# Reordering of the kernel's opening phase: first loads, first input norm, first projection groups

A Trainium2 kernel in raw Bass, reviewed for correctness before it was run.

## The reference

~~~python
import math
import jax
import jax.numpy as jnp
from jax import lax
import numpy as np
D_MODEL = 1024
BATCH = 1
SEQ = 1024
DEPTH = 2
N_META = 16
HEAD_DIM = 128
HA = 4
HB = 4
DA = HA * HEAD_DIM
DB = HB * HEAD_DIM
CONV_WIDTH = 4
CHUNK = 64
Q_BLOCK = 128
W_IN_COLS = 4 * DA + 2 * HA + 3 * DB
SSM_WIDTH = D_MODEL
GROUP = 16
N_GROUPS = SSM_WIDTH // GROUP
STATE = 64
D_FF = int(math.ceil(8 * D_MODEL / 3 / 256)) * 256
N_EVEN = (DEPTH + 1) // 2
N_ODD = DEPTH // 2
EPS = 1e-6
kernel_name = "hybrid_deltanet_stickbreak_s5_trunk"
def rms_norm(x, w):
    xf = x.astype(jnp.float32)
    y = xf * lax.rsqrt(jnp.mean(xf * xf, axis=-1, keepdims=True) + EPS)
    return (y * w.astype(jnp.float32)).astype(x.dtype)
def gated_rms_norm(o, z, w):
    of = o.astype(jnp.float32)
    y = of * lax.rsqrt(jnp.mean(of * of, axis=-1, keepdims=True) + EPS) * w.astype(jnp.float32)
    return (y * jax.nn.silu(z.astype(jnp.float32))).astype(z.dtype)
def l2_normalize(t):
    return t * lax.rsqrt(jnp.sum(t * t, axis=-1, keepdims=True) + EPS)
def pad_seq(t, front, back):
    return jnp.pad(t, [(0, 0), (front, back)] + [(0, 0)] * (t.ndim - 2))
def causal_depthwise_conv(x, w):
    k_len = w.shape[0]
    return lax.conv_general_dilated(
        x, w[:, None, :], window_strides=(1,), padding=[(k_len - 1, 0)],
        dimension_numbers=("NWC", "WIO", "NWC"), feature_group_count=x.shape[-1])
def gated_delta_rule_chunked(q, k, v, g, beta):
    bsz, seq_len, n_h, dk = q.shape
    dv = v.shape[-1]
    n_chunks = seq_len // CHUNK
    def chunks(t):
        t = t.reshape((bsz, n_chunks, CHUNK, n_h) + t.shape[3:])
        return jnp.moveaxis(jnp.moveaxis(t, 1, 0), 3, 2)
    qc, kc, vc, gc, bc = chunks(q), chunks(k), chunks(v), chunks(g), chunks(beta)
    G = jnp.cumsum(gc, axis=-1)
    incl = jnp.tril(jnp.ones((CHUNK, CHUNK), dtype=bool))
    strict = jnp.tril(jnp.ones((CHUNK, CHUNK), dtype=bool), -1)
    diff = G[..., :, None] - G[..., None, :]
    decay = jnp.where(incl, jnp.exp(jnp.where(incl, diff, 0.0)), 0.0)
    kb = kc * bc[..., None]
    lower = jnp.where(strict, jnp.einsum("nbhid,nbhjd->nbhij", kb, kc) * decay, 0.0)
    eye = jnp.eye(CHUNK, dtype=lower.dtype)
    rhs = jnp.concatenate([vc * bc[..., None], kb * jnp.exp(G)[..., None]], axis=-1)
    sol = lax.linalg.triangular_solve(lower + eye, rhs, left_side=True, lower=True,
                                      unit_diagonal=True)
    u_c, w_c = sol[..., :dv], sol[..., dv:]
    qk = jnp.where(incl, jnp.einsum("nbhid,nbhjd->nbhij", qc, kc) * decay, 0.0)
    q_dec = qc * jnp.exp(G)[..., None]
    k_dec = kc * jnp.exp(G[..., -1:] - G)[..., None]
    g_last = jnp.exp(G[..., -1])
    def step(S, xs):
        qk_n, qd_n, kd_n, u_n, w_n, gl_n = xs
        v_new = u_n - jnp.einsum("bhck,bhkv->bhcv", w_n, S)
        o = jnp.einsum("bhck,bhkv->bhcv", qd_n, S) + jnp.einsum("bhij,bhjv->bhiv", qk_n, v_new)
        S = S * gl_n[..., None, None] + jnp.einsum("bhck,bhcv->bhkv", kd_n, v_new)
        return S, o
    S0 = jnp.zeros((bsz, n_h, dk, dv), dtype=qc.dtype)
    _, o = lax.scan(step, S0, (qk, q_dec, k_dec, u_c, w_c, g_last))
    o = jnp.moveaxis(jnp.moveaxis(o, 2, 3), 0, 1)
    return o.reshape(bsz, seq_len, n_h, dv)
def stick_breaking_attention(q, k, v):
    bsz, seq_len, n_h, dh = q.shape
    n_blocks = -(-seq_len // Q_BLOCK)
    lp = n_blocks * Q_BLOCK
    q, k, v = pad_seq(q, 0, lp - seq_len), pad_seq(k, 0, lp - seq_len), pad_seq(v, 0, lp - seq_len)
    scale = dh ** -0.5
    key_pos = jnp.arange(lp)
    def block(start):
        qb = lax.dynamic_slice_in_dim(q, start, Q_BLOCK, axis=1)
        z = jnp.einsum("bqhd,bkhd->bhqk", qb, k, preferred_element_type=jnp.float32) * scale
        causal = key_pos[None, :] < (start + jnp.arange(Q_BLOCK))[:, None]
        log_1m = jnp.where(causal, jax.nn.log_sigmoid(-z), 0.0)
        csum = jnp.cumsum(log_1m, axis=-1)
        log_w = jax.nn.log_sigmoid(z) + (csum[..., -1:] - csum)
        w = jnp.where(causal, jnp.exp(log_w), 0.0)
        return jnp.einsum("bhqk,bkhd->bqhd", w.astype(v.dtype), v)
    out = lax.map(block, jnp.arange(n_blocks) * Q_BLOCK)
    out = jnp.moveaxis(out, 0, 1).reshape(bsz, lp, n_h, dh)
    return out[:, :seq_len]
def deltanet_stickbreak_mixer(u, w_in, conv_w, a_log, dt_bias, out_norm, w_out):
    bsz, seq_len, _ = u.shape
    proj = u @ w_in
    qkv_a, z_a, b_a, a_a, qkv_b = jnp.split(
        proj, [3 * DA, 4 * DA, 4 * DA + HA, 4 * DA + 2 * HA], axis=-1)
    qkv_a = jax.nn.silu(causal_depthwise_conv(qkv_a, conv_w)).astype(jnp.float32)
    q_a, k_a, v_a = (t.reshape(bsz, seq_len, HA, HEAD_DIM) for t in jnp.split(qkv_a, 3, axis=-1))
    q_a = l2_normalize(q_a) * HEAD_DIM ** -0.5
    k_a = l2_normalize(k_a)
    beta = jax.nn.sigmoid(b_a.astype(jnp.float32))
    g = -jnp.exp(a_log.astype(jnp.float32)) * jax.nn.softplus(
        a_a.astype(jnp.float32) + dt_bias.astype(jnp.float32))
    front = CHUNK - N_META
    back = (-(seq_len + front)) % CHUNK
    o_a = gated_delta_rule_chunked(pad_seq(q_a, front, back), pad_seq(k_a, front, back),
                                   pad_seq(v_a, front, back), pad_seq(g, front, back),
                                   pad_seq(beta, front, back))[:, front:front + seq_len]
    o_a = gated_rms_norm(o_a, z_a.reshape(bsz, seq_len, HA, HEAD_DIM), out_norm)
    q_b, k_b, v_b = (t.reshape(bsz, seq_len, HB, HEAD_DIM) for t in jnp.split(qkv_b, 3, axis=-1))
    o_b = stick_breaking_attention(q_b, k_b, v_b)
    o = jnp.concatenate([o_a.reshape(bsz, seq_len, DA), o_b.reshape(bsz, seq_len, DB)], axis=-1)
    return o @ w_out
def s5_mixer(u, w_in, lam_re, lam_im, log_step, b_re, b_im, c_re, c_im, d_skip, w_glu):
    bsz, seq_len, _ = u.shape
    h = (u @ w_in).astype(jnp.float32)
    hg = h.reshape(bsz, seq_len, N_GROUPS, GROUP)
    lam_re = lam_re.astype(jnp.float32)
    lam_im = lam_im.astype(jnp.float32)
    dt = jnp.exp(log_step.astype(jnp.float32))[:, None]
    mag = jnp.exp(lam_re * dt)
    a_re = mag * jnp.cos(lam_im * dt)
    a_im = mag * jnp.sin(lam_im * dt)
    den = lam_re * lam_re + lam_im * lam_im
    f_re = ((a_re - 1.0) * lam_re + a_im * lam_im) / den
    f_im = (a_im * lam_re - (a_re - 1.0) * lam_im) / den
    b_re = b_re.astype(jnp.float32)
    b_im = b_im.astype(jnp.float32)
    bb_re = f_re[..., None] * b_re - f_im[..., None] * b_im
    bb_im = f_re[..., None] * b_im + f_im[..., None] * b_re
    bu_re = jnp.einsum("gpc,blgc->lbgp", bb_re, hg)
    bu_im = jnp.einsum("gpc,blgc->lbgp", bb_im, hg)
    a_re_l = jnp.broadcast_to(a_re, (seq_len, 1, N_GROUPS, STATE))
    a_im_l = jnp.broadcast_to(a_im, (seq_len, 1, N_GROUPS, STATE))
    def combine(e1, e2):
        ar1, ai1, br1, bi1 = e1
        ar2, ai2, br2, bi2 = e2
        return (ar1 * ar2 - ai1 * ai2, ar1 * ai2 + ai1 * ar2,
                ar2 * br1 - ai2 * bi1 + br2, ar2 * bi1 + ai2 * br1 + bi2)
    _, _, x_re, x_im = lax.associative_scan(combine, (a_re_l, a_im_l, bu_re, bu_im), axis=0)
    y = (jnp.einsum("gcp,lbgp->blgc", c_re.astype(jnp.float32), x_re)
         - jnp.einsum("gcp,lbgp->blgc", c_im.astype(jnp.float32), x_im))
    y = y.reshape(bsz, seq_len, SSM_WIDTH) + d_skip.astype(jnp.float32) * h
    y = jax.nn.gelu(y).astype(u.dtype)
    val, gate = jnp.split(y @ w_glu, 2, axis=-1)
    return val * jax.nn.sigmoid(gate)
def swiglu_ffn(x, w_gate, w_up, w_down):
    return (jax.nn.silu(x @ w_gate) * (x @ w_up)) @ w_down
def setup_inputs(seed: int = 0) -> dict:
    key = jax.random.key(seed)
    ks = jax.random.split(key, 32)
    f32 = jnp.float32
    def nrm(k, shape, scale):
        return jax.random.normal(k, shape, f32) * scale
    def gain(k, shape):
        return 1.0 + 0.02 * jax.random.normal(k, shape, f32)
    dt = jnp.exp(jax.random.uniform(ks[13], (N_EVEN, HA), f32, math.log(1e-3), math.log(1e-1)))
    lam_im0 = jnp.pi * jnp.arange(STATE, dtype=f32)
    return {
        "x": nrm(ks[0], (BATCH, SEQ, D_MODEL), 1.0),
        "meta_tokens": nrm(ks[1], (N_META, D_MODEL), 1.0),
        "norm_mix_pre": gain(ks[2], (DEPTH, D_MODEL)),
        "norm_mix_post": gain(ks[3], (DEPTH, D_MODEL)),
        "norm_ffn_pre": gain(ks[4], (DEPTH, D_MODEL)),
        "norm_ffn_post": gain(ks[5], (DEPTH, D_MODEL)),
        "ffn_w_gate": nrm(ks[6], (DEPTH, D_MODEL, D_FF), D_MODEL ** -0.5),
        "ffn_w_up": nrm(ks[7], (DEPTH, D_MODEL, D_FF), D_MODEL ** -0.5),
        "ffn_w_down": nrm(ks[8], (DEPTH, D_FF, D_MODEL), D_FF ** -0.5),
        "hyb_w_in": nrm(ks[9], (N_EVEN, D_MODEL, W_IN_COLS), D_MODEL ** -0.5),
        "hyb_conv_w": nrm(ks[10], (N_EVEN, CONV_WIDTH, 3 * DA), CONV_WIDTH ** -0.5),
        "dn_a_log": jnp.log(jax.random.uniform(ks[11], (N_EVEN, HA), f32, 1.0, 16.0)),
        "dn_dt_bias": dt + jnp.log(-jnp.expm1(-dt)),
        "dn_out_norm": gain(ks[12], (N_EVEN, HEAD_DIM)),
        "hyb_w_out": nrm(ks[14], (N_EVEN, DA + DB, D_MODEL), (DA + DB) ** -0.5),
        "ssm_w_in": nrm(ks[15], (N_ODD, D_MODEL, SSM_WIDTH), D_MODEL ** -0.5),
        "ssm_lambda_re": -0.5 + 0.01 * jax.random.normal(ks[16], (N_ODD, N_GROUPS, STATE), f32),
        "ssm_lambda_im": lam_im0 + 0.01 * jax.random.normal(ks[17], (N_ODD, N_GROUPS, STATE), f32),
        "ssm_log_step": jax.random.uniform(ks[18], (N_ODD, N_GROUPS), f32, math.log(1e-3), math.log(1e-1)),
        "ssm_b_re": nrm(ks[19], (N_ODD, N_GROUPS, STATE, GROUP), (2 * GROUP) ** -0.5),
        "ssm_b_im": nrm(ks[20], (N_ODD, N_GROUPS, STATE, GROUP), (2 * GROUP) ** -0.5),
        "ssm_c_re": nrm(ks[21], (N_ODD, N_GROUPS, GROUP, STATE), (2 * STATE) ** -0.5),
        "ssm_c_im": nrm(ks[22], (N_ODD, N_GROUPS, GROUP, STATE), (2 * STATE) ** -0.5),
        "ssm_d": nrm(ks[23], (N_ODD, SSM_WIDTH), 1.0),
        "ssm_w_glu": nrm(ks[24], (N_ODD, SSM_WIDTH, 2 * D_MODEL), SSM_WIDTH ** -0.5),
    }
def reference(x, meta_tokens, norm_mix_pre, norm_mix_post, norm_ffn_pre, norm_ffn_post,
              ffn_w_gate, ffn_w_up, ffn_w_down, hyb_w_in, hyb_conv_w, dn_a_log, dn_dt_bias,
              dn_out_norm, hyb_w_out, ssm_w_in, ssm_lambda_re, ssm_lambda_im, ssm_log_step,
              ssm_b_re, ssm_b_im, ssm_c_re, ssm_c_im, ssm_d, ssm_w_glu):
    bsz = x.shape[0]
    meta = jnp.broadcast_to(meta_tokens[None].astype(x.dtype), (bsz, N_META, x.shape[-1]))
    h = jnp.concatenate([meta, x], axis=1)
    for i in range(DEPTH):
        j = i // 2
        hn = rms_norm(h, norm_mix_pre[i])
        if i % 2 == 0:
            m = deltanet_stickbreak_mixer(hn, hyb_w_in[j], hyb_conv_w[j], dn_a_log[j],
                                          dn_dt_bias[j], dn_out_norm[j], hyb_w_out[j])
        else:
            m = s5_mixer(hn, ssm_w_in[j], ssm_lambda_re[j], ssm_lambda_im[j], ssm_log_step[j],
                         ssm_b_re[j], ssm_b_im[j], ssm_c_re[j], ssm_c_im[j], ssm_d[j], ssm_w_glu[j])
        h = h + rms_norm(m.astype(h.dtype), norm_mix_post[i])
        hn = rms_norm(h, norm_ffn_pre[i])
        f = swiglu_ffn(hn, ffn_w_gate[i], ffn_w_up[i], ffn_w_down[i])
        h = h + rms_norm(f, norm_ffn_post[i])
    return h[:, N_META:]
_drawn_inputs = setup_inputs
def setup_inputs(seed=0):
    import zlib
    import numpy as np
    out = dict(_drawn_inputs(seed))
    spreads = {}
    factors = {'norm_mix_post': 2.724,
     'norm_ffn_post': 3.451,
     'dn_out_norm': 5.081,
     'ssm_lambda_re': 200.0,
     'ssm_lambda_im': 30.296,
     'ssm_log_step': 33.28,
     'ssm_b_re': 41.288,
     'ssm_b_im': 41.872,
     'ssm_c_re': 41.576,
     'ssm_c_im': 41.632}
    for name, (base, spread) in spreads.items():
        noise = np.random.default_rng([zlib.crc32(name.encode()), seed]).standard_normal(out[name].shape)
        drawn = base * np.exp(spread * noise) if base else spread * noise
        out[name] = jnp.asarray(drawn.astype(out[name].dtype))
    for name, factor in factors.items():
        out[name] = (out[name] * factor).astype(out[name].dtype)
    return out
~~~

## The kernel before

This version passed the check below.

Parts that the change does not touch are left out, as marked.

~~~python
from contextlib import ExitStack
import numpy as np
import concourse.bass as bass
from concourse import mybir
F32 = mybir.dt.float32
F32R = mybir.dt.float32r
I32 = mybir.dt.int32
ALU = mybir.AluOpType
ACT = mybir.ActivationFunctionType
P = 128
N_META, SEQ, D = 16, 1024, 1024
T = N_META + SEQ
KT = D // P
HEADS = 4
HD = 128
EPS = 1e-6
D_FF = 2816
PAIRS = D_FF // (2 * P)
CUTS = [(0, 352), (352, 344), (696, 344)]
LATE_CUTS = [(N_META, 352 - N_META), (352, 344), (696, 344)]
CW = 352
BLOCKS = (T + P - 1) // P
TAIL = T - (BLOCKS - 1) * P
T_ROWS = BLOCKS * P
FRONT = T_ROWS - T
DQ, DK, DV, DZ, SQ, SK, SV = 0, 4, 8, 12, 16, 20, 24
N_PROJ = 28
FIRST_FILLED = 20
LEVEL_FILL = {(3, 1): 1, (4, 0): 1, (4, 1): 2, (5, 0): 1, (5, 1): 2, (6, 0): 1, (6, 1): 1, (1, 0): 1,
              (1, 1): 2, (2, 0): 1, (2, 1): 2, (3, 0): 1}
FIRST_BLOCK_FILL = {(1, 0): 2, (1, 1): 1, (2, 0): 1, (2, 1): 1, (3, 0): 1, (3, 1): 1}
LAST_LEVEL_FILL = {(4, 1): 2, (5, 0): 1, (5, 1): 2, (6, 0): 1, (6, 1): 2}
G_CH, STATE, CH = 16, 64, 8
N_GROUPS = D // G_CH
S_PAIRS = N_GROUPS // 2
NJ = T // CH
NY = SEQ // CH
FIRST_Y = NJ - NY
QP = 4
GPT = 8
SLOTS = 6
STREAM = [
# ... lines 43 to 52 left out
N_SLABS = sum(n * len(s) for _, n, s in STREAM)
(MIX_PRE, MIX_POST, FFN_PRE, FFN_POST), W_CONV, W_ONORM, A_LOG, DT_BIAS = (
    [0, 16, 32, 48], 64, 112, 113, 114)
N_SMALL = 115
C_ID, C_ONES, C_INCL, C_LEVEL, C_SEL, C_STRICT, C_SHIFT = [P * i for i in (0, 1, 2, 3, 10, 18, 19)]
N_CONST = P * 21
N_CONST_USED = P * 18
LEVELS = 7
HB = P // 2
S_LRE, S_LIM, S_LOG, S_BRE, S_BIM, S_CRE, S_CIM, S_D = 0, 32, 64, 96, 608, 1120, 1632, 2144
N_S5 = S_D + N_GROUPS
S5_EARLY_AT = 11100
TOEPLITZ_LAG = PAIRS - KT
B_BC, B_PHB, B_PHA, B_PR, B_MAG8, B_D = 0, 256, 384, 456, 528, 532
N_TAB = 540
A_WIN, A_PH, A_WOUT = 0, 1024, 2176
A_TOEPLITZ = 3200
N_SET_A, N_SET, N_SET_ALL = 2176, 3200, A_TOEPLITZ + GPT * P
MAG8_AT = 18900
LAGS = 2 * CH - 1
TWO_PI_A = 6.28125
TWO_PI_B = float(np.float32(0.00193500518798828125))
TWO_PI_C = float(2 * np.pi - TWO_PI_A - TWO_PI_B)
GATE_GROUPS = len(CUTS)
GROUPS_BEFORE = {"gates": 0, "in_proj": 3, "w_out_a": 87, "w_out_b": 93, "ssm_in": 111, "glu_a": 135, "glu_b": 147}
# ... lines 78 to 80 left out
V_AT = 4
HEAD_GROUPS = [(i + 4) // 4 for i in range(BLOCKS)]
# ... lines 83 to 87 left out
GATE_DVE = 3
BUILD_MARKS = 25
# ... lines 90 to 95 left out
class Chain:
# ... lines 97 to 108 left out
    def enter(self, i, i0, per):
        self.loop, self.start = (i, per), self.n
        self.n -= i0 * per
        self.i0 = i0
    def leave(self, count):
        i, per = self.loop
        assert self.n + self.i0 * per - self.start == per, (self.n + self.i0 * per - self.start, per)
# ... lines 116 to 126 left out
DN_WORDS = 16 * 512 + 12
# ... lines 128 to 143 left out
LEVELS_OF = [4] + [LEVELS] * (BLOCKS - 1)
# ... lines 145 to 253 left out
def trunk(nc, xT, wstream, small_in, const_in, s5_in, outT):
    with ExitStack() as ctx:
        def sb(name, shape, dt=F32):
            return ctx.enter_context(nc.sbuf_tensor(name, shape, dt))
        def sem(name):
            return ctx.enter_context(nc.semaphore(name))
        resid = [nc.dram_tensor(f"resid{i}", (P, KT, T), F32, kind="Internal").ap() for i in range(3)]
        proj = nc.dram_tensor("proj", (N_PROJ, P, T_ROWS), F32, kind="Internal").ap()
        s5_u = nc.dram_tensor("s5_u", (KT, CH, P, NJ), F32, kind="Internal").ap()
        s5_y = nc.dram_tensor("s5_y", (KT, P, GPT * NY), F32, kind="Internal").ap()
        s5_tab = nc.dram_tensor("s5_tab", (P, KT + 1, N_TAB), F32, kind="Internal").ap()
        s5_set = nc.dram_tensor("s5_set", (KT, P, N_SET_ALL), F32, kind="Internal").ap()
        s5_k = nc.dram_tensor("s5_k", (G_CH, KT, GPT, LAGS * G_CH), F32, kind="Internal").ap()
        x_hi = sb("x_hi", [P, KT, T], F32R)
        x_lo = sb("x_lo", [P, KT, T], F32R)
        with ExitStack() as shared:
            place = lambda name, size: shared.enter_context(nc.sbuf_tensor(name, [P, size], F32))
# ... lines 271 to 283 left out
        AREA = 19264
# ... lines 285 to 294 left out
        psum = ctx.enter_context(nc.psum_tensor("psum", [P, 8, 512], F32))
# ... lines 296 to 309 left out
        up_bank, fill_bank = bank[1], bank[2]
        stage_loaded = [sem(f"stage_loaded{i}") for i in range(2)]
        split_done = sem("split_done")
        high_split = sem("high_split")
        params_loaded = sem("params_loaded")
        zeros_written = sem("zeros_written")
        x_ready = sem("x_ready")
        group_done = sem("group_done")
        group_free = sem("group_free")
        nm_loaded = [sem(f"nm_loaded{i}") for i in range(2)]
        first_loaded = [nm_loaded[0], nm_loaded[1], sem("first_loaded")]
        nm_square = sem("nm_square")
        nm_log = sem("nm_log")
        nm_root = sem("nm_root")
        nm_resid = sem("nm_resid")
        nm_normed = sem("nm_normed")
        nm_high = sem("nm_high")
        nm_sum = sem("nm_sum")
        nm_folded = sem("nm_folded")
        nm_pool_folded = sem("nm_pool_folded")
        nm_stored = [sem(f"nm_stored{i}") for i in range(2)]
        gate_dve = sem("gate_dve")
        gate_act = sem("gate_act")
        conv_done = sem("conv_done")
        glu_gate = sem("glu_gate")
# ... lines 335 to 364 left out
        U_BUFS = len(s5_u_in)
        def u_steps(j):
            tile = dn_result[j // 2][:, j % 2, :] if j < 4 else spare_slots[j % 2][:, 0:T]
            return tile.rearrange("p (s j) -> p s j", s=CH)
        def u_third(j, c):
            a, n = CUTS[c]
            return u_steps(j)[:, :, a // CH:(a + n) // CH].rearrange("p s j -> p j s")
        nv = norm_views(carve, A1)
        norm_sums = bank[7]
        first_h = [nv["h"][0], nv["h"][1], carve(3 * T_ROWS, KT, 344)]
        halves_of = lambda x: [x[:, 4 * i:4 * i + 4] for i in range(2)]
        sq_halves = halves_of(nv["sq"])
        first_sq = [sq_halves, [carve(3 * T_ROWS + KT * 344, 4, 344), carve(A1 + 3 * KT * CW, 4, 344)], sq_halves]
        first_sums = [bank[7], bank[6], bank[7]]
        DOWN_BANKS = 3
        def glu_bank(t, v):
            return bank[6 + v] if t == 2 else bank[2 * (t % 3) + v]
        def sums_of(r, c):
            return first_sums[c] if r == 0 else bank[0] if (r, c) == (4, 2) else norm_sums
        def out_tile(c, place):
            return (place + 4) % 6 if c == 2 else place
        def acc_complete(r, c, half):
            if r == 1:
                return group_free, 6 + GROUPS_BEFORE["w_out_b"] + 6 * (c + 1)
            if r == 3:
                return glu_mul, 3 + 15 + 3 * (c + 1)
            return down_free, DOWN_BANKS + 24 * (PAIRS * r // 2 - 1) + 8 * c + 4 * (half + 1)
        def folded(r):
            return r in (1, 3)
        POOL_FOLDS = [(2, 0, 0), (2, 0, 1), (2, 1, 0), (4, 0, 0), (4, 1, 0)]
# ... lines 395 to 417 left out
        def _(sp):
# ... lines 419 to 456 left out
                if m + 2 < KT:
                    sp.wait_ge(s5["x"], m + 1)
                    load_phases(m + 2)
                if m:
                    load_y(m - 1)
                if m + 2 < KT:
                    sp.wait_ge(s5["y"], m + 1)
                    load_out_weights(m + 2, s)
                if m and m + 3 < KT:
                    load_u(m + 3)
            sp.dma_start(const[:, 0:2 * P], const_in[:, 0:2 * P]).then_inc(params_loaded, 16)
            sp.dma_start(small[:], small_in).then_inc(params_loaded, 16)
            for c in (1, 2):
                a, n = CUTS[c]
                sp.dma_start(first_h[c][:, :, 0:n], xT[:, :, a:a + n]).then_inc(first_loaded[c], 16)
            for at, end in ((C_INCL, C_LEVEL), (C_SEL, N_CONST_USED)):
                sp.dma_start(const[:, at:end], const_in[:, at:end]).then_inc(zeros_written, 16)
            masks = lambda x: x.rearrange("p (l c) -> p l c", c=P)
            for half, r in enumerate(half_rows):
                cols = slice(HB * half, HB * half + HB)
                at, end = C_LEVEL, C_LEVEL + P * (LEVELS - 1)
                sp.dma_start(masks(const[r, at:end])[:, :, 0:HB], masks(const_in[r, at:end])[:, :, cols]
                             ).then_inc(zeros_written, 16)
                sp.dma_start(const[r, end:end + HB], const_in[r, C_ID:C_ID + P][:, cols]).then_inc(zeros_written, 16)
            def by_channel(name, slab):
                return slab.rearrange("(g c) w -> c g w", g=GPT) if name[0:3] == "glu" else slab
            for name, count, slots in STREAM:
                base = first_slab(name)
                def load(i, name=name, slots=slots, base=base, js=range(SLOTS)):
                    for j, slot in list(enumerate(slots))[js.start:js.stop]:
                        n = base + i * len(slots) + j
                        sp.wait_ge(split_done, n + 1)
                        sp.dma_start(stage[:, slot % 2, :], by_channel(name, wstream[n])
                                     ).then_inc(stage_loaded[slot % 2], 16)
                if name == "ssm_in":
                    load(0)
# ... lines 493 to 502 left out
                    s5_first_loads(1)
                    load_win(2)
                    load_win(3)
                    load_u(2)
                    load_u(3)
                elif name == "glu_a":
                    load(0, js=range(0, 2))
                    for m in range(KT):
                        s5_tile(m)
                        if m in (1, 3):
                            load(0, js=range(2 + m // 2, 3 + m // 2))
                    load_y(KT - 1)
                elif count == 1:
                    load(0)
                elif count == 2:
                    load(0)
                    load(1)
                elif name == "ffn0":
                    with sp.Fori(0, TOEPLITZ_LAG) as i:
                        load(i)
                    sp.wait_ge(zeros_written, 16 * 11)
                    with sp.Fori(TOEPLITZ_LAG, count) as i:
                        load(i)
                        copy_toeplitz(i - TOEPLITZ_LAG)
                else:
# ... lines 528 to 530 left out
        def _(pool):
# ... lines 532 to 534 left out
            def split(name, chosen, i, before, slots=None):
                slots = slots or slots_of(name)[1]
                for j, slot in enumerate(slots):
# ... lines 538 to 542 left out
                    n = first_slab(name) + i * len(slots) + j
                    pool.wait_ge(stage_loaded[h], (use + 1) * 16)
                    if before is not None:
                        pool.wait_ge(*last_reader(before, i - 1, slot))
# ... lines 547 to 561 left out
                    pool.tensor_tensor(per_block(w_lo[:, slot, :]), src, per_block(w_hi[:, slot, :]).bitcast(F32),
                                       ALU.subtract).then_inc(split_done, 1)
            all_ones = ones.rearrange("p (a c) -> p a c", a=1).to_broadcast([P, KT, P])
            pool.wait_ge(params_loaded, 32)
# ... lines 566 to 576 left out
            def pool_fold(r, c, m):
                n = cuts_of(r)[c][1]
                pool.wait_ge(nm_square, 2 * norm_event(r, c, m) + 2)
                low, high = (x[:, :, 0:n] for x in sq_halves)
                pool.tensor_tensor(low, low, high, ALU.add).then_inc(nm_pool_folded, 1)
# ... lines 582 to 605 left out
        def _(pe):
            mm = pe.matmul
            def gemm(out, slot, k, xk, cut, first, last, hi=x_hi, lo=x_lo):
# ... lines 609 to 612 left out
                return mm(out[:, 0:n], w_lo[:, slot, wk], hi[:, xk, a:a + n], start=False, stop=last)
            def tile_groups(name, i, group0, js=None):
                _, slots = slots_of(name)
                for j, slot in list(enumerate(slots))[js or slice(None)]:
                    pe.wait_ge(split_done, split_value(name, i, j))
                    for c, cut in enumerate(CUTS):
                        g = group0 + (i * len(slots) + j) * len(CUTS) + c
                        pe.wait_ge(group_free, g + 1)
                        for k in range(KT):
                            last = gemm(bank[(j * len(CUTS) + c) % 6], slot, k, k, cut, k == 0, k == KT - 1)
                        last.then_inc(group_done, 1)
            def halved_gemm(out, slot, cut, piece):
                a, n = cut
# ... lines 626 to 636 left out
                return last
            def first_group(name, b, c):
                pe.wait_ge(split_done, split_value(name, 0, 0))
                halved_gemm(bank[b], slots_of(name)[1][0], CUTS[c], c).then_inc(group_done, 1)
            def cut_groups(name, i, group0, c, places):
                _, slots = slots_of(name)
                for p in places:
                    j = out_tile(c, p)
                    pe.wait_ge(split_done, split_value(name, i, j))
                    pe.wait_ge(group_free, group0 + len(slots) * c + p + 1)
                    for k in range(KT):
                        last = gemm(bank[p], slots[j], k, k, CUTS[c], k == 0, k == KT - 1)
                    last.then_inc(group_done, 1)
            def glu_groups(name, i, item, pair, c, parts=(0, 1)):
                _, slots = slots_of(name)
                for v in parts:
                    pe.wait_ge(split_done, split_value(name, i, 2 * pair + v))
                    if v == 0:
                        pe.wait_ge(glu_mul, item + 1)
                    for k in range(KT):
                        last = gemm(glu_bank(item, v), slots[2 * pair + v], k, k, LATE_CUTS[c], k == 0, k == KT - 1)
                    last.then_inc(group_done, 1)
            def norm_sum(r, c, m):
                n = cuts_of(r)[c][1]
                e = norm_event(r, c, m)
                sums, sq = sums_of(r, c), first_sq[c] if r == 0 else sq_halves
                if r == 0:
                    if c == 2:
                        pe.wait_ge(nm_normed, 2)
                elif r == 4 and c == 2:
                    pe.wait_ge(act_f32, 12 * PAIRS + 1)
                elif r == 4 and c:
                    pe.wait_ge(nm_resid, 2 * (3 * (r - 1) + c))
                elif r and not m:
                    pe.wait_ge(nm_normed, 2 * (3 * r + c))
                elif r:
                    pe.wait_ge(nm_resid, 2 * (3 * (r - 1) + c + 1))
                by_pool = (r, c, m) in POOL_FOLDS
                planes = KT // 2 if folded(r) or by_pool else KT
                if folded(r):
                    pe.wait_ge(nm_folded, fold_event(r, c, m) + 1)
                if by_pool:
                    pe.wait_ge(nm_pool_folded, POOL_FOLDS.index((r, c, m)) + 1)
                for k in range(planes):
                    if k % 4 == 0 and not folded(r) and not by_pool:
                        pe.wait_ge(nm_square, 2 * e + k // 4 + 1)
                    last = mm(sums[:, 0:n], ones, sq[k // 4][:, k % 4, 0:n], start=(k == 0), stop=(k == planes - 1))
                last.then_inc(nm_sum, 1)
            zb = s5_build_views(carve, A1)
            def build_turn(m, part):
                if part == 0:
                    pe.wait_ge(s5["m"], m + 1)
                pe.wait_ge(s5["win"], 2 * m + part + 1)
                for q in range(QP):
                    last = pe.transpose(bank[7][:, q * P:q * P + P], zb["m"][part][:, q, :], ident)
                last.then_inc(s5["win_t"], 1)
            def build_k(m):
# ... lines 694 to 699 left out
            def ffn(layer, r):
                name = f"ffn{layer}"
                base = layer * PAIRS
                def hidden(i, c, f, piece=None, between=None):
                    pe.wait_ge(split_done, split_value(name, i, 2 * f + 1))
                    step = (base + i) * 6 + 2 * c + f
                    pe.wait_ge(act_f32, step + 1)
# ... lines 707 to 715 left out
                def down(i, c):
                    pe.wait_ge(act_ready, (base + i) * 6 + 2 * c + 2)
                    for m in range(KT):
                        if m % 4 == 0:
                            pe.wait_ge(split_done, split_value(name, i, 4 + m // 4))
                        pe.wait_ge(down_free, (base + i) * 24 + c * 8 + m + 1)
                        b = bank[4 + (8 * c + m) % DOWN_BANKS]
# ... lines 723 to 761 left out
                hidden(end, 1, 1)
                norm_sum(r + 1, 0, 0)
                hidden(end, 2, 0)
                down(end, 1)
                if r + 1 < 4:
                    norm_sum(r + 1, 0, 1)
                hidden(end, 2, 1)
                norm_sum(r + 1, 1, 0)
                down(end, 2)
                if r + 1 == 4:
                    norm_sum(4, 2, 0)
            pe.wait_ge(params_loaded, 32)
            for c in range(3):
                norm_sum(0, c, 1)
            pe.wait_ge(group_free, 6)
            first_group("gates", 3, 0)
            first_group("gates", 4, 1)
            first_group("in_proj", 0, 0)
            first_group("in_proj", 1, 1)
            first_group("gates", 5, 2)
            first_group("in_proj", 2, 2)
            tile_groups("in_proj", 0, GATE_GROUPS, slice(1, 4))
            with pe.Fori(1, FIRST_FILLED // 4) as i:
                tile_groups("in_proj", i, GATE_GROUPS)
            rows = carve(0, T_ROWS)
            pe.wait_ge(gate_dve, GATE_DVE)
            for n in range(BLOCKS):
                last = pe.transpose(bank[6 + n // 8][:, n % 8 * 64:n % 8 * 64 + 64], rows[0:64, n * P:n * P + P],
                                    ident[0:64, 0:64])
            last.then_inc(cols_done, 1)
            def in_proj_steps(first, count):
                for at in range(first, first + count):
                    group, k = divmod(at, KT)
# ... lines 795 to 797 left out
                    if k == 0:
                        if c == 0:
                            pe.wait_ge(split_done, split_value("in_proj", i, j))
                        pe.wait_ge(group_free, g + 1 if tile == 0 else 6 + g)
                    out = bank[c] if tile == 0 else fill_bank
                    last = gemm(out, j, k, k, CUTS[c], k == 0, k == KT - 1)
                    if k == KT - 1:
                        last.then_inc(group_done, 1)
            in_proj_steps(0, 3 * KT)
            v = dn_views(carve)
# ... lines 808 to 813 left out
            def dn_sum_k(n):
                pe.wait_ge(dn["squares"], 2 * n + 1)
                if n:
                    pe.wait_ge(dn["rq"], n)
                mm(b_x, ones, v["rk"], start=True, stop=True).then_inc(dn["sums"], 1)
            def dn_sum_q(n):
                pe.wait_ge(dn["squares"], 2 * n + 2)
                pe.wait_ge(dn["kd"], n + 1)
                mm(b_x, ones, v["rq"], start=True, stop=True).then_inc(dn["sums"], 1)
            def dn_bcast_g(n):
                if n:
                    pe.wait_ge(dn["qk"], n)
                heads(lambda h, hs: mm(b_y[:, hs], const[0:64, C_SEL + h * P:C_SEL + h * P + P], rows[0:64, n * P:n * P + P],
                                       start=True, stop=True)).then_inc(dn["bcast_g"], 1)
            def dn_bcast_b(n):
                if n:
                    pe.wait_ge(dn["vt"], n)
                heads(lambda h, hs: mm(b_z[:, hs], const[0:64, C_SEL + (4 + h) * P:C_SEL + (5 + h) * P],
                                       rows[0:64, n * P:n * P + P], start=True, stop=True)).then_inc(dn["bcast_b"], 1)
            def dn_kk(n):
                w = v[n % 2]
# ... lines 835 to 837 left out
            def dn_k_turn(n):
                w = v[n % 2]
                pe.wait_ge(dn["kq"], n + 1)
                heads(lambda h, hs: pe.transpose(b_z[:, hs], w["k"][:, hs], ident)).then_inc(dn["k_t"], 1)
            def dn_v_turn(n):
                w = v[n % 2]
                pe.wait_ge(dn["kds"], n + 1)
                heads(lambda h, hs: pe.transpose(b_z[:, hs], w["v"][:, hs], ident)).then_inc(dn["v_t"], 1)
            def dn_qk(n):
                w = v[n % 2]
# ... lines 848 to 908 left out
            def dn_vn(n):
                w = v[n % 2]
                pe.wait_ge(dn["rhs"], n + 1)
                pe.wait_ge(dn["u_new"], n + 1)
                heads(lambda h, hs: mm(b_s1[:, hs], w["u"][:, hs], w["vt"][:, hs], start=True, stop=True)).then_inc(dn["vn"], 1)
            def dn_o(n, part):
                w = v[n % 2]
# ... lines 916 to 930 left out
            def dn_o_turn(n):
                pe.wait_ge(dn["o_norm"], n + 1)
                heads(lambda h, hs: pe.transpose(b_s0[:, hs], v[n % 2]["vt"][:, hs], ident)).then_inc(dn["o_t"], 1)
            def dn_level(n, lev, between_products=(), behind=()):
                dn_level_p(n, lev)
# ... lines 936 to 942 left out
            filled = [3 * KT]
            def fill(count):
                in_proj_steps(filled[0], count)
                filled[0] += count
# ... lines 947 to 1052 left out
            def ssm_piece(i, c, tiles=range(4)):
                for j in tiles:
                    pe.wait_ge(split_done, split_value("ssm_in", i, j))
                    g = GROUPS_BEFORE["ssm_in"] + 12 * i + 4 * c + j
                    pe.wait_ge(group_free, g + 1)
                    if (i, j) == (0, 0):
                        halved_gemm(bank[4 * c % 6], 0, CUTS[c], 6 + c).then_inc(group_done, 1)
                        continue
                    for k in range(KT):
                        last = gemm(bank[(4 * c + j) % 6], j, k, k, CUTS[c], k == 0, k == KT - 1)
                    last.then_inc(group_done, 1)
            def ssm_late(hs):
                for h in hs:
                    j, c = divmod(h, 3)
                    if c == 0:
                        pe.wait_ge(split_done, split_value("ssm_in", 1, j))
                    if h > 1:
                        pe.wait_ge(group_free, 6 + GROUPS_BEFORE["ssm_in"] + 12 + h - 1)
                    for k in range(KT):
                        last = gemm(bank[6 + h % 2], j, k, k, CUTS[c], k == 0, k == KT - 1)
                    last.then_inc(group_done, 1)
            ssm_piece(0, 0, (0, 1))
            norm_sum(2, 1, 1)
# ... lines 1076 to 1113 left out
            def glu_steps(items, ks):
                for t in items:
                    for v in range(2):
                        j = 2 * (t // 3) + v
                        if ks.start == 0:
                            pe.wait_ge(split_done, split_value("glu_a", 0, j))
                        for k in ks:
                            pe.wait_ge(s5["lo"], k + 1)
                            last = gemm(glu_bank(t, v), slots_of("glu_a")[1][j], k, k, LATE_CUTS[t % 3], k == 0, k == KT - 1)
                        if ks.stop == KT:
                            last.then_inc(group_done, 1)
            ssm_late((0,))
            pe.wait_ge(group_free, 6 + GROUPS_BEFORE["ssm_in"] + 12)
# ... lines 1127 to 1172 left out
        def _(act):
            A = nc.scalar.activation
# ... lines 1175 to 1184 left out
                elif c == 2:
                    act.wait_ge(x_ready, 2 * (3 * r + 1))
                elif r > 0:
                    act.wait_ge(x_ready, 2 * (3 * (r - 1) + (3 if c == 0 else 2)))
                act.dma_start(nv["h"][c % 2][:, :, 0:n], stream_in[r][:, :, a:a + n]).then_inc(nm_loaded[c % 2], 16)
            def norm_square(r, c, m):
                a, n = cuts_of(r)[c]
                e = norm_event(r, c, m)
                sq = first_sq[c] if r == 0 else sq_halves
                if r == 0:
                    act.wait_ge(first_loaded[c], 16)
                x = first_h[c][:, :, 0:n] if r == 0 else nv["h"][c % 2][:, :, 0:n] if m else acc[:, :, a:a + n]
                if r == 0 and c == 2:
                    act.wait_ge(nm_sum, 1)
                elif r:
                    act.wait_ge(nm_sum, e)
                for half in range(2):
                    ks = slice(4 * half, 4 * half + 4)
                    if r and not m:
                        act.wait_ge(*acc_complete(r, c, half))
                    elif r:
                        act.wait_ge(nm_resid, 2 * (3 * (r - 1) + c) + half + 1)
                    A(sq[half][:, :, 0:n], x[:, ks], ACT.Square).then_inc(nm_square, 1)
            def norm_root(r, c, m):
                n = cuts_of(r)[c][1]
                e = norm_event(r, c, m)
                rs = sums_of(r, c)[:, 0:n]
                nc.scalar.preload_act_table_set("natural_log_exp_and_others")
                act.wait_ge(nm_sum, e + 1)
                A(rs, rs, ACT.Ln, scale=1.0 / D, bias=eps_col).then_inc(nm_log, 1)
                act.wait_ge(nm_log, e + 1)
                A(rs, rs, ACT.Exp, scale=-0.5).then_inc(nm_root, 1)
            def norm_store(r, c):
# ... lines 1218 to 1220 left out
                for ks in parts:
                    act.wait_ge(nm_resid, 2 * (3 * (r - 1) + c) + ks.stop // 4)
                    act.dma_start(stream_out[r][:, ks, o:o + n], nv["h"][c % 2][:, ks, 0:n]
                                  ).then_inc(nm_stored[c % 2], 16)
            def norm_high(r, c):
                a, n = cuts_of(r)[c]
                h = first_h[c] if r == 0 else nv["h"][c % 2]
                for half in range(2):
                    ks = slice(4 * half, 4 * half + 4)
                    act.wait_ge(nm_normed, 2 * (3 * r + c) + half + 1)
                    A(x_hi[:, ks, a:a + n], h[:, ks, 0:n], ACT.Copy).then_inc(nm_high, 1)
            norm_load(0, 0)
            act.wait_ge(eps_ready, 3)
            for _i in range(6):
                act.sem_inc(group_free, 1)
            for i in range(2):
                act.sem_inc(proj_stored[i], 16)
            for i in range(4):
                act.sem_inc(u_stored[i], 16)
            norm_square(0, 0, 1)
            norm_square(0, 1, 1)
            norm_root(0, 0, 1)
            norm_square(0, 2, 1)
            norm_root(0, 1, 1)
            norm_high(0, 0)
            norm_high(0, 1)
            norm_root(0, 2, 1)
            norm_high(0, 2)
            early = s5_tables(carve, S5_EARLY_AT)
            act.wait_ge(x_ready, 6)
            act.dma_start(early["par"], s5_in).then_inc(s5["params"], 16)
            rows = carve(0, T_ROWS)
            ga, gb = carve(T_ROWS, T_ROWS), carve(2 * T_ROWS, T_ROWS)
            nc.scalar.preload_act_table_set("natural_log_exp_and_others")
            act.wait_ge(nm_normed, 6)
            ch(A(gate_col[0:4, :], small[0:4, A_LOG:A_LOG + 1], ACT.Exp))
            act.wait_ge(gate_dve, 1)
            for c, (a, n) in enumerate(CUTS):
                act.wait_ge(group_done, (1, 2, 5)[c])
                at = FRONT + a
                A(rows[32:36, at:at + n], bank[3 + c][32:36, 0:n], ACT.Exp, scale=-1.0)
                A(ga[0:4, at:at + n], bank[3 + c][0:4, 0:n], ACT.Identity, bias=small[0:4, DT_BIAS:DT_BIAS + 1]
                  ).then_inc(group_free, 1)
            cb, ct, po = conv_views(carve)
            def proj_store(u, s):
                act.dma_start(proj[u][:, FRONT:T_ROWS], po[s % 2]).then_inc(proj_stored[s % 2], 16)
            def conv_tiles(i):
                for s in range(4):
                    u = 4 * i + s
                    par = s % 2
                    act.wait_ge(conv_done, u + 1)
                    for c, (a, n) in enumerate(CUTS):
                        act.wait_ge(group_done, GATE_GROUPS + 3 * u + c + 1)
                        A(cb[par][:, 3 + a:3 + a + n], bank[(3 * s + c) % 6][:, 0:n], ACT.Copy).then_inc(group_free, 1)
                    act.wait_ge(conv_done, u + 3)
# ... lines 1276 to 1279 left out
            def plain_tiles(tiles, func, scale=1.0):
                for u in tiles:
# ... lines 1282 to 1284 left out
                    for c, (a, n) in enumerate(CUTS):
                        act.wait_ge(group_done, GATE_GROUPS + 3 * u + c + 1)
                        last = A(po[par][:, a:a + n], bank[(3 * s + c) % 6][:, 0:n], func, scale=scale)
                        last.then_inc(group_free, 1)
# ... lines 1289 to 1368 left out
            def filled_evac(group):
# ... lines 1370 to 1373 left out
                if c == 0 and tile > 1:
                    act.wait_ge(proj_stored[u % 2], 16 * (1 + u // 2))
                act.wait_ge(group_done, g + 1)
                A(filled_out[u % 2][:, a:a + n], (bank[c] if tile == 0 else fill_bank)[:, 0:n], ACT.Copy
                  ).then_inc(group_free, 1)
                if c == len(CUTS) - 1:
                    act.wait_ge(group_free, 6 + g + 1)
                    act.dma_start(proj[u][:, FRONT:T_ROWS], filled_out[u % 2]).then_inc(proj_stored[u % 2], 16)
            def filled_evac_at(n, lev):
                if n and lev in (1, 4):
# ... lines 1384 to 1504 left out
            def load_head(hd):
                for m, x in ((SV, "v"), (SQ, "q"), (SK, "k")):
                    act.dma_start(sv[x][hd % 2], proj[m + hd][:, FRONT:T_ROWS]).then_inc(sk[f"loaded{hd % 2}"], 16)
            end = len(CUTS) * (N_PROJ - FIRST_FILLED)
            filled_evac(end - 3)
# ... lines 1510 to 1706 left out
            z = s5_views(carve)
            def ssm_evac(i, c, js):
                a, n = CUTS[c]
                for j in js:
                    g = GROUPS_BEFORE["ssm_in"] + 4 * c + j
                    act.wait_ge(group_done, g + 1)
                    A(u_third(j, c), bank[(4 * c + j) % 6][:, 0:n].rearrange("p (j s) -> p j s", s=CH),
                      ACT.Copy).then_inc(group_free, 1)
# ... lines 1715 to 1717 left out
            def ssm_late_evac(hs):
                for h in hs:
# ... lines 1720 to 1722 left out
                    if c == 0 and j > 1:
                        act.wait_ge(u_moved[j % 2], 16)
                    act.wait_ge(group_done, g + 1)
                    A(u_third(4 + j, c), bank[6 + h % 2][:, 0:n].rearrange("p (j s) -> p j s", s=CH),
                      ACT.Copy).then_inc(group_free, 1)
# ... lines 1728 to 1805 left out
            def glu_sigmoid(items):
                for t in items:
                    n = LATE_CUTS[t % 3 if t < 15 else (t - 15) // 3][1]
                    act.wait_ge(group_done, GROUPS_BEFORE["glu_a"] + 2 * t + 2)
                    act.wait_ge(glu_mul, t + 2)
                    A(gate[t % 2][:, 0:n], glu_bank(t, 1)[:, 0:n], ACT.Sigmoid).then_inc(glu_gate, 1)
# ... lines 1812 to 1836 left out
        def _(dve):
            V = nc.vector
# ... lines 1839 to 1863 left out
            def square_fold(r, c, m):
                n = cuts_of(r)[c][1]
                dve.wait_ge(nm_square, 2 * norm_event(r, c, m) + 2)
                low, high = (x[:, :, 0:n] for x in sq_halves)
                V.tensor_tensor(low, low, high, add).then_inc(nm_folded, 1)
            def norm_pre(r, c):
                n = cuts_of(r)[c][1]
                h, rr = first_h[c] if r == 0 else nv["h"][c % 2], norm_scale(r, c, 1)
                if r > 0:
                    dve.wait_ge(nm_stored[c % 2], 16 * (r if c == 1 else 2 * (r - 1) + c // 2 + 1))
                for k in range(KT):
# ... lines 1875 to 1877 left out
                    if k % 4 == 3:
                        last.then_inc(nm_normed, 1)
            def norm_low(r, c, halves=(0, 1)):
                a, n = cuts_of(r)[c]
                h = first_h[c] if r == 0 else nv["h"][c % 2]
# ... lines 1883 to 1887 left out
            V.memset(sb_eps[:, 0:1], EPS).then_inc(eps_ready, 1)
            V.memset(sb_eps[:, 1:2], EPS * HD).then_inc(eps_ready, 1)
            V.memset(carve(18300, FRONT), 0.0).then_inc(eps_ready, 1)
            for s_, k_ in ((act_f32, 2), (down_free, DOWN_BANKS), (conv_done, 2), (glu_mul, 3), (proj_out, 2)):
                for _i in range(k_):
                    dve.sem_inc(s_, 1)
            rows = carve(0, T_ROWS)
            ga, gb, keep = carve(T_ROWS, T_ROWS), carve(2 * T_ROWS, T_ROWS), carve(3 * T_ROWS, T_ROWS)
            ch(V.memset(rows, 0.0))
            ch(V.memset(ga, 0.0))
            ch.sync()
            V.memset(gb, 0.0).then_inc(gate_dve, 1)
            dve.wait_ge(params_loaded, 32)
            norm_pre(0, 0)
            norm_pre(0, 1)
            norm_low(0, 0)
            norm_low(0, 1)
            norm_pre(0, 2)
            norm_low(0, 2)
            cb, ct, po = conv_views(carve)
            dve.wait_ge(x_ready, 6)
            ch(V.memset(keep, 1.0))
            ch.sync()
            ch(V.memset(keep.rearrange("p (b t) -> p b t", t=P)[:, :, 0:1], 0.0))
            for i in range(2):
                ch(V.memset(cb[i][:, 0:3], 0.0))
            ch.sync()
            with dve.Fori(0, 3) as i:
                ch.enter(i, 0, 12)
                for s in range(4):
                    u, par = 4 * i + s, s % 2
# ... lines 1919 to 2470 left out
            LOWS_BEHIND = {5: (0, 1), 6: (2, 3), 7: (4, 5, 6, 7)}
# ... lines 2472 to 2501 left out
def kernel(**inputs):
# ... lines 2503 to 2564 left out
    aps = [nc.dram_tensor(k, a.shape, F32, kind="ExternalInput").ap() for k, a in arrays.items()]
    out = nc.dram_tensor("outT", (P, KT, SEQ), F32, kind="ExternalOutput").ap()
# ... lines 2567 to 2571 left out
~~~

## The change

The change shortens the start of the kernel. The first two weight slabs are queued ahead of the third slice of x, and the squares of the second slice move from ScalarE to VectorE under a new semaphore, `first_square`. Each slice is then normalised and split in turn, so TensorE can run the first gate and projection groups on slice 0 before it sums slice 2. Sixteen throwaway matmuls into a bank not yet in use keep TensorE busy while the first data arrives.

~~~diff
--- before.py
+++ after.py
@@ -318,8 +318,9 @@
         group_free = sem("group_free")
         nm_loaded = [sem(f"nm_loaded{i}") for i in range(2)]
         first_loaded = [nm_loaded[0], nm_loaded[1], sem("first_loaded")]
         nm_square = sem("nm_square")
+        first_square = sem("first_square")
         nm_log = sem("nm_log")
         nm_root = sem("nm_root")
         nm_resid = sem("nm_resid")
         nm_normed = sem("nm_normed")
@@ -373,9 +374,10 @@
         norm_sums = bank[7]
         first_h = [nv["h"][0], nv["h"][1], carve(3 * T_ROWS, KT, 344)]
         halves_of = lambda x: [x[:, 4 * i:4 * i + 4] for i in range(2)]
         sq_halves = halves_of(nv["sq"])
-        first_sq = [sq_halves, [carve(3 * T_ROWS + KT * 344, 4, 344), carve(A1 + 3 * KT * CW, 4, 344)], sq_halves]
+        first_sq = [sq_halves, [carve(3 * T_ROWS + KT * 344, 4, 344), carve(A1 + 3 * KT * CW, 4, 344)],
+                    sq_halves]
         first_sums = [bank[7], bank[6], bank[7]]
         DOWN_BANKS = 3
         def glu_bank(t, v):
             return bank[6 + v] if t == 2 else bank[2 * (t % 3) + v]
@@ -465,11 +467,16 @@
                 if m and m + 3 < KT:
                     load_u(m + 3)
             sp.dma_start(const[:, 0:2 * P], const_in[:, 0:2 * P]).then_inc(params_loaded, 16)
             sp.dma_start(small[:], small_in).then_inc(params_loaded, 16)
-            for c in (1, 2):
+            def load_first_x(c):
                 a, n = CUTS[c]
                 sp.dma_start(first_h[c][:, :, 0:n], xT[:, :, a:a + n]).then_inc(first_loaded[c], 16)
+            load_first_x(1)
+            for n, slot in ((0, 5), (1, 0)):
+                sp.wait_ge(split_done, n + 1)
+                sp.dma_start(stage[:, slot % 2, :], wstream[n]).then_inc(stage_loaded[slot % 2], 16)
+            load_first_x(2)
             for at, end in ((C_INCL, C_LEVEL), (C_SEL, N_CONST_USED)):
                 sp.dma_start(const[:, at:end], const_in[:, at:end]).then_inc(zeros_written, 16)
             masks = lambda x: x.rearrange("p (l c) -> p l c", c=P)
             for half, r in enumerate(half_rows):
@@ -511,8 +518,14 @@
                         s5_tile(m)
                         if m in (1, 3):
                             load(0, js=range(2 + m // 2, 3 + m // 2))
                     load_y(KT - 1)
+                elif name == "gates":
+                    pass
+                elif name == "in_proj":
+                    load(0, js=range(1, 4))
+                    with sp.Fori(1, count) as i:
+                        load(i)
                 elif count == 1:
                     load(0)
                 elif count == 2:
                     load(0)
@@ -662,8 +675,10 @@
                 sums, sq = sums_of(r, c), first_sq[c] if r == 0 else sq_halves
                 if r == 0:
                     if c == 2:
                         pe.wait_ge(nm_normed, 2)
+                    if c == 1:
+                        pe.wait_ge(first_square, 2)
                 elif r == 4 and c == 2:
                     pe.wait_ge(act_f32, 12 * PAIRS + 1)
                 elif r == 4 and c:
                     pe.wait_ge(nm_resid, 2 * (3 * (r - 1) + c))
@@ -677,9 +692,9 @@
                     pe.wait_ge(nm_folded, fold_event(r, c, m) + 1)
                 if by_pool:
                     pe.wait_ge(nm_pool_folded, POOL_FOLDS.index((r, c, m)) + 1)
                 for k in range(planes):
-                    if k % 4 == 0 and not folded(r) and not by_pool:
+                    if k % 4 == 0 and not folded(r) and not by_pool and (r, c) != (0, 1):
                         pe.wait_ge(nm_square, 2 * e + k // 4 + 1)
                     last = mm(sums[:, 0:n], ones, sq[k // 4][:, k % 4, 0:n], start=(k == 0), stop=(k == planes - 1))
                 last.then_inc(nm_sum, 1)
             zb = s5_build_views(carve, A1)
@@ -770,14 +785,17 @@
                 down(end, 2)
                 if r + 1 == 4:
                     norm_sum(4, 2, 0)
             pe.wait_ge(params_loaded, 32)
-            for c in range(3):
-                norm_sum(0, c, 1)
+            for _i in range(16):
+                mm(bank[5][:, 0:P], ones, ident, start=True, stop=True)
+            norm_sum(0, 0, 1)
+            norm_sum(0, 1, 1)
             pe.wait_ge(group_free, 6)
             first_group("gates", 3, 0)
+            first_group("in_proj", 0, 0)
+            norm_sum(0, 2, 1)
             first_group("gates", 4, 1)
-            first_group("in_proj", 0, 0)
             first_group("in_proj", 1, 1)
             first_group("gates", 5, 2)
             first_group("in_proj", 2, 2)
             tile_groups("in_proj", 0, GATE_GROUPS, slice(1, 4))
@@ -1193,11 +1211,9 @@
                 sq = first_sq[c] if r == 0 else sq_halves
                 if r == 0:
                     act.wait_ge(first_loaded[c], 16)
                 x = first_h[c][:, :, 0:n] if r == 0 else nv["h"][c % 2][:, :, 0:n] if m else acc[:, :, a:a + n]
-                if r == 0 and c == 2:
-                    act.wait_ge(nm_sum, 1)
-                elif r:
+                if r:
                     act.wait_ge(nm_sum, e)
                 for half in range(2):
                     ks = slice(4 * half, 4 * half + 4)
                     if r and not m:
@@ -1237,16 +1253,16 @@
                 act.sem_inc(proj_stored[i], 16)
             for i in range(4):
                 act.sem_inc(u_stored[i], 16)
             norm_square(0, 0, 1)
-            norm_square(0, 1, 1)
             norm_root(0, 0, 1)
+            for _i in range(2):
+                act.sem_inc(nm_square, 1)
             norm_square(0, 2, 1)
-            norm_root(0, 1, 1)
             norm_high(0, 0)
-            norm_high(0, 1)
-            norm_root(0, 2, 1)
-            norm_high(0, 2)
+            for c in (1, 2):
+                norm_root(0, c, 1)
+                norm_high(0, c)
             early = s5_tables(carve, S5_EARLY_AT)
             act.wait_ge(x_ready, 6)
             act.dma_start(early["par"], s5_in).then_inc(s5["params"], 16)
             rows = carve(0, T_ROWS)
@@ -1255,9 +1271,9 @@
             act.wait_ge(nm_normed, 6)
             ch(A(gate_col[0:4, :], small[0:4, A_LOG:A_LOG + 1], ACT.Exp))
             act.wait_ge(gate_dve, 1)
             for c, (a, n) in enumerate(CUTS):
-                act.wait_ge(group_done, (1, 2, 5)[c])
+                act.wait_ge(group_done, (1, 3, 5)[c])
                 at = FRONT + a
                 A(rows[32:36, at:at + n], bank[3 + c][32:36, 0:n], ACT.Exp, scale=-1.0)
                 A(ga[0:4, at:at + n], bank[3 + c][0:4, 0:n], ACT.Identity, bias=small[0:4, DT_BIAS:DT_BIAS + 1]
                   ).then_inc(group_free, 1)
@@ -1896,15 +1912,16 @@
             ch(V.memset(rows, 0.0))
             ch(V.memset(ga, 0.0))
             ch.sync()
             V.memset(gb, 0.0).then_inc(gate_dve, 1)
+            dve.wait_ge(first_loaded[1], 16)
+            for half in range(2):
+                x = first_h[1][:, 4 * half:4 * half + 4, 0:CUTS[1][1]]
+                V.tensor_tensor(first_sq[1][half][:, :, 0:CUTS[1][1]], x, x, mul).then_inc(first_square, 1)
             dve.wait_ge(params_loaded, 32)
-            norm_pre(0, 0)
-            norm_pre(0, 1)
-            norm_low(0, 0)
-            norm_low(0, 1)
-            norm_pre(0, 2)
-            norm_low(0, 2)
+            for c in range(3):
+                norm_pre(0, c)
+                norm_low(0, c)
             cb, ct, po = conv_views(carve)
             dve.wait_ge(x_ready, 6)
             ch(V.memset(keep, 1.0))
             ch.sync()
~~~

## The check

The check is the build for the chip, then a run in the instruction-level simulator with its race detector on. The run must end, and the outputs must be finite and agree with the reference within bounds. The ways it can end:

A. it passes
B. a data race: two accesses to the same memory (SBUF, PSUM or DRAM) that nothing orders, a PSUM bank conflict among them
C. a semaphore race: a wait that different increments can meet, or an increment or clear that is not ordered with a wait and can change what the wait sees
D. deadlock or hang: instructions wait on each other for ever, whether the build finds the cycle, the simulator stops, or the run times out
E. NaN or inf turns up in an output or on the way
F. wrong values: finite, but they differ from the reference by more than the check allows
G. a read of memory that was never written or still holds another tile's data, or an access out of bounds
H. the build refuses the kernel: no space, an operand or instruction that the hardware rules do not allow, or a check of the builder such as low-precision accumulation
I. the chip stops the program with an error

## The review, before the run

**`nm_square` counts.** ScalarE no longer squares slice 1, so two `act.sem_inc(nm_square, 1)` stand in for it. `norm_square(0, 0, 1)` gives 1 and 2, the two increments give 3 and 4, and `norm_square(0, 2, 1)` gives 5 and 6. PE waits for 1 and 2 in sum 0, skips the wait for `(0, 1)`, and waits for 5 and 6 in sum 2. Later rounds see the same totals.

A sequencer increment can overtake an unfinished activation; the Trainium skill's PSUM page warns of this. Here `norm_root(0, 0, 1)` comes first and waits for `nm_sum` 1. PE raises that only after seeing `nm_square` 2, so neither early wait can be met by the wrong increment.

**Square buffers.** `first_sq[0]` and `first_sq[2]` are both `sq_halves`. The explicit `act.wait_ge(nm_sum, 1)` before the slice-2 squares is gone, but the same wait inside `norm_root(0, 0, 1)` now precedes them. PE has finished reading by then.

`first_sq[1]` is written by DVE after `dve.wait_ge(first_loaded[1], 16)` and read by PE after `pe.wait_ge(first_square, 2)`. The in-place `norm_pre(0, 1)` on `first_h[1]` is ordered behind those reads through `first_square`, `nm_sum`, `nm_root`. Shapes agree: [128, 4, 344] on both sides, all F32.

**Norm banks.** Sums use banks 7, 6, 7. Sum 2 overwrites bank 7 only after `pe.wait_ge(nm_normed, 2)`, and `norm_pre` still runs in order 0, 1, 2. ScalarE and DVE have left bank 7 by then.

**Group order.** `group_done` now counts gates 0, in_proj 0, gates 1, in_proj 1, gates 2, in_proj 2. The gate evacuation's tuple `(1, 3, 5)` matches. The `conv_tiles` waits of 4, 5 and 6 cover in_proj groups finishing at 2, 4 and 6. Gates 2 and in_proj 2 keep positions 5 and 6, so slot-reuse waits built on those totals still hold.

**Deadlock.** PE runs sum 0, sum 1, two groups on slice 0, then sum 2. Those groups need only slice 0's high and low parts and slabs 0 and 1. DVE reaches `norm_low(0, 0)` without needing slice 2's sum. ScalarE reaches `norm_high(0, 0)` once slice 2 has loaded and been squared. `norm_root(0, 1, 1)` needs sum 1, which precedes the groups. No cycle.

SP now waits for `split_done` 1 and 2 before loading slice 2. The `n + 1` convention with two stage buffers implies two priming increments. They are in unseen code, presumably on Pool, and should not depend on slice 2.

**Weight stream.** Slabs 0 and 1 are loaded by hand to stage halves 1 and 0. `load(0, js=range(1, 4))` issues slabs 2, 3, 4, and `sp.Fori(1, count)` continues at 5. Nothing is loaded twice or skipped, and halves alternate. `by_channel` changes only "glu" slabs. Slot 5 for gates is not visible, but an odd slot fits the alternation.

**Load semaphore.** `first_loaded[1]` aliases `nm_loaded[1]`. ScalarE lost its direct wait on it, but learns of completion through DVE, PE and `nm_sum` 2 before queuing any later load there.

**Warm-up matmuls.** They read `ones` and `ident` after `params_loaded` 32 and write columns 0:128 of bank 5 with `start=True, stop=True`. Nothing reads bank 5 until the third gate group has rewritten it. The Trainium skill's PSUM page says matmuls start and complete in program order, so these repeated writes are ordered. This is the least trusted place, because no semaphore separates them and a stricter detector could object.

**Smaller points.** One extra semaphore must fit the 256 on the core, of which some are reserved. `mul` must exist beside `add` in the DVE block. Numerics are unchanged: x times x replaces Square.

Chances: A 0.85, B 0.05, C 0.03, D 0.03, E 0.005, F 0.015, G 0.01, H 0.01, I 0.

Forecast: A.

## The result

The version passed the check. It also gave the right result on a Trainium2 chip.

## Which parts matter

Each of these was run through the same check:

- the change without its part at lines 377 to 472 (from `first_sq = [sq_halves, [carve(3 * T_ROWS + KT * 344, 4, 344), carve(A1`) of the kernel before: deadlocked ("DeadlockException: Deadlock detected! / simulate(): machine quiescent with 25 timeline(s) still parked — deadlock: /   core 0 I-12129: parked on SemWait { wait: SyncWait { sync_type: semaphore, id: 119, ant_name: Some("nm_sum"), wait_mode: sem_ge_imm, wait_value: Some(3), wait_reg: None }, receive_overhead_ns: 8 }")
- the change without its part at lines 681 to 779 (from `if k % 4 == 0 and not folded(r) and not by_pool:`) of the kernel before: passed the check
- the change without its part at lines 1259 to 1906 (from `act.wait_ge(group_done, (1, 2, 5)[c])`) of the kernel before: deadlocked ("DeadlockException: Deadlock detected! / simulate(): machine quiescent with 60 timeline(s) still parked — deadlock: /   core 0 I-12124: parked on SemWait { wait: SyncWait { sync_type: semaphore, id: 119, ant_name: Some("nm_sum"), wait_mode: sem_ge_imm, wait_value: Some(2), wait_reg: None }, receive_overhead_ns: 8 }")

## Why

**`group_done` order.** After sums 0 and 1, PE's order is now gates 0, in_proj 0, sum 2, gates 1, in_proj 1, gates 2, in_proj 2. Gate group 1, in bank 4, therefore completes third, and ScalarE's wait became `act.wait_ge(group_done, (1, 3, 5)[c])`. With the old 2 and the new order, the wait would be met by in_proj group 0 in bank 0, and ScalarE could read bank 4 before its matmuls finished. That slip was not run alone: the run that restored the 2 also lost the DVE squares, put back the old DVE order, and stopped earlier.

The run that put back the old PE order kept the 3 and passed. There gate group 1 is second, so waiting for 3 is merely late.

**Squares of slice 1.** DVE writes `first_sq[1]` after `dve.wait_ge(first_loaded[1], 16)`, and PE reads it after `pe.wait_ge(first_square, 2)`. Without the DVE part, nothing raises `first_square`. In PE's code that wait stands in `norm_sum(0, 1, 1)`, ahead of its `nm_sum` increment, so `nm_sum` stays at 1. ScalarE then waits in `norm_root(0, 1, 1)` for 2, and the run printed `nm_sum` with `wait_value: Some(2)`.

**`nm_square` totals.** Two `act.sem_inc(nm_square, 1)` replace the increments that ScalarE's own squares of slice 1 used to give. Slice 2 thus still ends at 6, and later rounds keep their numbers. Without the two, the count would stop at 4 while PE waits for 5 (not run).

Their place matters too. They follow `norm_root(0, 0, 1)`, which waits for `nm_sum` 1, and PE raises that only after it has seen `nm_square` 2. Put before it, they could satisfy PE's wait for slice 0 while the squares are unfinished (not run).

By the code, the exemption `(r, c) != (0, 1)` is not needed to pass, since the two substitutes meet the wait for 3 and 4 and `first_square` still guards the data. The run that restored that wait passed, but it also had the old PE order and no warm-up matmuls.

**Reuse of `sq_halves` and bank 7.** The direct wait for `nm_sum` 1 before slice 2's squares was removed. The one inside `norm_root(0, 0, 1)` now precedes them on ScalarE, so PE has finished reading `sq_halves`. Sum 2 enters bank 7 only after `pe.wait_ge(nm_normed, 2)`.

**Weight stream.** Three edits belong together: the two hand loads, `elif name == "gates": pass`, and `load(0, js=range(1, 4))`. The first run dropped the hand loads and kept the other two, so slabs 0 and 1 were never loaded.

In PE's code, `first_group("gates", 3, 0)`, which waits for `split_done`, stands ahead of `norm_sum(0, 2, 1)`. PE therefore never raised `nm_sum` to 3. ScalarE, further on in `norm_root(0, 2, 1)`, waited for it, which agrees with the printed `wait_value: Some(3)`.

**Warm-up matmuls.** They write bank 5, which gate group 2 later writes on the same engine; the start flag of that group stands in lines left out. The pass with them shows that they do no harm here. The passing run without them also had the old PE order, so it fits the reading that correctness does not need them but does not isolate it.

**Not settled.** Only one parked wait is printed for each deadlock; the rest of each chain is read from the code. The initial value of `split_done`, on which SP's two new waits rest, stands in lines left out; the pass shows only that it suffices.

## On a chip

Here the chip run also gave the right result, so correctness is settled for that run. A bare `act.sem_inc` may fire before earlier activations complete: the Trainium skill's PSUM page says a sequencer instruction waits only for dispatch of the earlier ones. In the code the `nm_sum` wait closes this for `nm_square`. Nothing shown measures whether the reorder or the warm-up matmuls save time.

## The review in hindsight

The forecast was right. Two steps decided it: the recount of `group_done` ("The gate evacuation's tuple `(1, 3, 5)` matches") and the check that the stand-in increments come after `norm_root(0, 0, 1)`. The review also named the dependencies that the two failing runs broke: in the deadlock walk, "Those groups need only slice 0's high and low parts and slabs 0 and 1", and under the square buffers, PE's read after `pe.wait_ge(first_square, 2)`.

One debatable choice is "the least trusted place", the warm-up matmuls. The review had already closed it with program order on one engine, and the runs passed with and without them. The doubt was better spent on the coupled edits: the hand loads with the skipped `gates` entry, and the tuple with PE's order.

The assumption that `split_done` is primed was marked as unseen, which was fair.

## What to carry to other kernels

When work moves from one engine to another, check that the new producer signals the consumer and that the old semaphore's running total is made up for later rounds, at a point where no earlier wait can be met by it. When one engine's opening order changes, recount every wait on its running total. When loads are pulled out of a loop, confirm that the loop skips exactly those loads: dropping the hand loads while keeping the skip deadlocked here, and the printed wait was on a norm semaphore far from the loads.
